# A change to a kernel

A Trainium2 kernel in raw Bass. Each change is traced through the code before it is run; then its result is given, and at the end why.

## The inputs

From the reference program:

~~~python
D_MODEL = 1024
BATCH = 1
SEQ = 256
DEPTH = 2
CTX_LEN = 256
GRID_W = 64
HEAD_DIM = 64
SSM_WIDTH = 512
SSM_GROUP = 16
SSM_GROUPS = SSM_WIDTH // SSM_GROUP
SSM_STATE = 64
DT_MIN = 0.001
DT_MAX = 0.1
GQA_HEADS = 8
GQA_KV_HEADS = 2
GQA_WIDTH = GQA_HEADS * HEAD_DIM
GQA_KV_WIDTH = GQA_KV_HEADS * HEAD_DIM
NA_HEADS = 8
NA_WIDTH = NA_HEADS * HEAD_DIM
NA_WIN_H = 8
NA_WIN_W = 16
Q_BLOCK = 128
ROPE_BASE = 10000.0
N_BRANCH = 3
IN_WIDTHS = (SSM_WIDTH, GQA_WIDTH, GQA_KV_WIDTH, GQA_KV_WIDTH, NA_WIDTH, NA_WIDTH, NA_WIDTH, N_BRANCH * D_MODEL)
IN_WIDTH = sum(IN_WIDTHS)
N_EXPERTS = 16
N_EXPERT_GROUPS = 4
EXPERTS_PER_GROUP = N_EXPERTS // N_EXPERT_GROUPS
TOP_K = 2
EXPERT_FF = 512
NORM_EPS = 1e-6
kernel_name = "hybrid_s5_gqa_natten_moe_dit"
~~~

The reference program's inputs, by name, type and shape:

~~~text
x: float32 [1, 256, 1024]
c: float32 [1, 1024]
ctx: float32 [1, 256, 1024]
c_ctx: float32 [1024]
w_mod: float32 [2, 1024, 6144]
b_mod: float32 [2, 6144]
norm1_g: float32 [2, 1024]
norm2_g: float32 [2, 1024]
w_in: float32 [2, 1024, 5888]
ssm_lam_re: float32 [2, 2, 32, 64]
ssm_lam_im: float32 [2, 2, 32, 64]
ssm_log_dt: float32 [2, 2, 32]
ssm_b_re: float32 [2, 2, 32, 64, 16]
ssm_b_im: float32 [2, 2, 32, 64, 16]
ssm_c_re: float32 [2, 2, 32, 16, 64]
ssm_c_im: float32 [2, 2, 32, 16, 64]
ssm_d: float32 [2, 512]
ssm_w_glu: float32 [2, 512, 512]
gqa_q_norm_g: float32 [2, 64]
gqa_k_norm_g: float32 [2, 64]
na_rpb: float32 [2, 8, 15, 31]
w_branch: float32 [2, 3, 512, 1024]
w_out: float32 [2, 1024, 1024]
router_w: float32 [1024, 16]
router_b: float32 [16]
moe_w_gate: float32 [2, 16, 1024, 512]
moe_w_up: float32 [2, 16, 1024, 512]
moe_w_down: float32 [2, 16, 512, 1024]
final_norm_g: float32 [1024]
~~~

## The kernel

This version passes the check below. Parts that the changes do not touch are left out, as marked.

~~~python
import math
from contextlib import ExitStack
import numpy as np
import concourse.bass as bass
from concourse import mybir
F32 = mybir.dt.float32
ALU = mybir.AluOpType
ACT = mybir.ActivationFunctionType
AX = mybir.AxisListType
P = 128
D = 1024
KD = D // P
CTX, LAT = 256, 256
NTOK = CTX + LAT
LAYERS = 2
GRID_W = 64
GRID_H = LAT // GRID_W
HD = 64
HEADS = 8
WID = 512
KW = WID // P
WIN_W = 16
RPB_ROWS, RPB_COLS = 15, 31
RPB_PAD = 2 * GRID_W - 1
NGRP, GRP, NST = 32, 16, 64
STEP = P // GRP
NCH = NTOK // STEP
NCC = CTX // STEP
GQ = 4
NQ = NGRP // GQ
# ... lines 31 to 41 left out
MOD1 = 4
# ... lines 43 to 62 left out
CON, N_CON = columns(("ident", P), ("head_mean", P), ("model_mean", P), ("rot", P), ("cos", LAT), ("sin", LAT),
                     ("iota", BS), ("far_cols", GRID_W), ("rw", KD * 32), ("rb", NEXP), ("fg", KD),
# ... lines 65 to 67 left out
TWO_PI_2 = float(np.float32(2 * math.pi - TWO_PI_1))
TWO_PI_3 = 2 * math.pi - TWO_PI_1 - TWO_PI_2
PI_BELOW = 3.1415925
R_FIRST, R_SECOND, R_PICK, R_NONE = 20, 21, 22, 23
R_ROW, R_PART = 1, 4
BANKS = 4
def attention_pairs(layer):
    return [(br, i, q0, CTX if q0 < CTX else NTOK)
            for br in range(2) for i in range(KW) for q0 in range(0 if layer == 0 else CTX, NTOK, P)]
LAG = 3
AHEAD = 2
BRANCHES = (1, 2, 0)
IN_ROUND = {5: 0, 6: 1, 7: 2, 8: 3}
def next_mod(l, q):
    return [IN_ROUND[q]] if l + 1 < LAYERS and q in IN_ROUND else []
def mod_jobs(l, blocks):
    return [(l, kind, n) for n in blocks for kind in ("mr", "mc")]
def projections(l):
    return ([(l, "qa", m) for m in range(KW)] + [(l, "ka"), (l, "va")] + [(l, "kn", m) for m in range(2)] +
            [(l, "vn", m) for m in range(KW)] + [(l, "kn", m) for m in range(2, KW)] +
            [(l, "qn", m) for m in range(KW)])
IN_LOOP = 1 + NQ + 1 + AHEAD
SHARED = (6, 7)
def in_loop(fill, q):
    return fill[IN_LOOP:IN_LOOP + 2] if q == 0 else fill[IN_LOOP + 1 + q:IN_LOOP + 2 + q]
def mix_order():
    order = [("gate", hf, b, m) for hf in range(2) for b in BRANCHES for m in range(KW)]
    return order[:KW] + [("glu", m) for m in range(KW)] + order[KW:]
def slot_steps(l):
    fill = projections(l)
    mod = lambda of, n: [((of, "mr", n, half), [("mod", of, n, half)]) for half in range(2)]
    def projected(job):
        _, kind, m = (*job, 0)[:3]
        if kind in ("ka", "va"):
            return [(job, [("kv", 0)])]
        return [(job, [("vn", 0), ("vn", 1)] if kind == "vn" else [(kind, m // 2)])]
    steps = []
    if l == 0:
        for n in range(MOD1):
            steps += mod(0, n)
    steps += [((l, "u", m), [("u", m // 2)]) for m in range(KW)]
    for job in fill[:IN_LOOP]:
        steps += projected(job)
    for q in range(NQ + 1):
        for n in next_mod(l, q):
            steps += mod(l + 1, n)
        for job in in_loop(fill, q):
            steps += projected(job)
        if q < NQ:
            steps += mod(l, MOD1 + q)
    for kind, *at in mix_order():
        if kind == "glu":
            steps.append(((l, "glu", *at), [("glu", 0)]))
        else:
            hf, b, m = at
            steps += [((l, "gate", hf, b, m), [("gate", hf, b, m // 2)]), ((l, "br", hf, b, m), [("br", hf, b)])]
    steps += [((l, "wo", m), [("wo", m // 2)]) for m in range(KD)]
    return steps + [((l, "ms2"), [])]
def slot_tables(l):
    steps = slot_steps(l)
    last = {name: i for i, (_, names) in enumerate(steps) for name in names}
    at = {name: i for i, name in enumerate(dict.fromkeys(n for _, names in steps for n in names))}
    order, done, release = list(at), 0, {}
    for i, (job, names) in enumerate(steps):
        n = done
        while n < len(order) and last[order[n]] < i:
            n += 1
        release[job], done = n - done, n
        assert all(at[name] < done + RING for name in names), job
    assert done == len(order)
    return at, release
# ... lines 139 to 146 stand in the diff
    return counts
ON_SP = 4
def tile_jobs():
    names = []
    for l in range(LAYERS):
        names += [(l, "ms1"), (l, "ms1_sum")] if l == 0 else [(l, "ms1")]
        if l == 0:
            names += mod_jobs(0, range(MOD1))
        names += [(l, "u", m) for m in range(KW)]
        fill = projections(l)
        names.append(fill[0])
        for q in range(NQ + 1):
            names += [(l, "wt", q, 0), (l, "wt", q, 1)] if q < NQ else []
            names += [(l, "st", q - 1)] if q else []
            names += fill[1 + q:2 + q] if q < NQ - 1 else []
        names += fill[NQ:IN_LOOP]
        for q in range(NQ + 1):
            names += [(l, "z", q, 0), (l, "z", q, 1)] if q < NQ else []
            late = [(l, "mc", MOD1 + q - 1)] if q else []
            late += [(l + 1, "mr", n) for n in next_mod(l, q)]
            out = [(l, "y", q - 1), (l, "yb", q - 1)] if q else []
            names += out + late if q < NQ else late + out
            names += [(l, "qk_ms", q)] if q <= KW else []
            names += [(l + 1, "mc", n) for n in next_mod(l, q)]
            names += in_loop(fill, q)
            names += [(l, "mr", MOD1 + q)] if q < NQ else []
            names += [(l, "rope", q)] if q <= KW else []
        n_pairs = len(attention_pairs(l))
        for u in range(n_pairs + LAG + 1):
            names += [(l, "sc", u, 0), (l, "sc", u, 1)] if u < n_pairs else []
        for kind, *at in mix_order():
            names += [(l, "glu", *at)] if kind == "glu" else [(l, "gate", *at), (l, "br", *at)]
        names += [(l, "wo", m) for m in range(KD)]
        names += [(l, "ms2"), (l, "ms2_sum"), (l, "rt"), (l, "rt_sum")]
        names += [(l, "ht", t, n) for t in range(0 if l == 0 else CTX // P, NTOK // P) for n in range(2)]
        names += [(l, "rank")]
    names.append((LAYERS, "ms1"))
    return {n: i for i, n in enumerate(names)}
JOB = tile_jobs()
AT, RELEASE = zip(*(slot_tables(l) for l in range(LAYERS)))
N_STATIC = [len(at) for at in AT]
FIRST = [sum(N_STATIC[k] + NEXP * RING for k in range(l)) for l in range(LAYERS)]
USED = [sum(N_STATIC[:l]) for l in range(LAYERS)]
class Link:
    def __init__(self, eng, sem):
        self.eng, self.sem, self.n = eng, sem, 0
    def __call__(self, ins, more=0):
        self.n += 1
        ins.then_inc(self.sem, 1)
        self.eng.wait_ge(self.sem, self.n + more)
def spread(ap, axis, n):
    v = ap.unsqueeze(axis)
    shape = list(v.shape)
    shape[axis] = n
    return v.broadcast_to(shape)
def backbone(nc, xT, wpack, misc, ssm, dskip, rpb, const, outT):
    ctx = ExitStack()
    with ctx:
        def sb(name, shape):
            return ctx.enter_context(nc.sbuf_tensor(name, shape, F32))
        def sem(name):
            return ctx.enter_context(nc.semaphore(name))
        def sems(name, n):
            return [sem(f"{name}{i}") for i in range(n)]
        u_dram = nc.dram_tensor("u_scratch", [STEP, KW, P, NCH], F32, kind="Internal").ap()
        y_dram = nc.dram_tensor("y_scratch", [STEP, KW, P, NCH], F32, kind="Internal").ap()
        sorted_in = nc.dram_tensor("sorted_in", [MAXBLK * BS, D], F32, kind="Internal").ap()
        sorted_out = nc.dram_tensor("sorted_out", [MAXBLK * BS, D], F32, kind="Internal").ap()
        x = sb("x", [P, KD, NTOK])
        h = sb("h", [P, KD, NTOK])
# ... lines 217 to 239 left out
        arena = sb("arena", [P, ARENA])
# ... lines 241 to 275 left out
        bias, a4 = cut(a3, [2, HEADS, GRID_H, GRID_W])
        probs, a5 = cut(a4, [LAG + 1, 2, NTOK])
        pt, a5 = cut(a5, [2, 2, NTOK // P, P])
        yt, a5 = cut(a5, [KW, STEP * NCH])
# ... lines 280 to 335 left out
        u_out, ug_in, y_out, y_in = sem("u_out"), sem("ug_in"), sem("y_out"), sem("y_in")
        wm_done, carried = sem("wm_done"), sem("carried")
        trig_in, trig_out = sem("trig_in"), sem("trig_out")
        cp_other = sem("cp_other")
        pow_done, cp_done, zd_done, tm_in = sem("pow_done"), sem("cp_done"), sem("zd_done"), sem("tm_in")
        qsq_done, qnorm_done, rope_done = sem("qsq_done"), sem("qnorm_done"), sem("rope_done")
        bias_in = sem("bias_in")
        max_done, inv_done, prob_done = sem("max_done"), sem("inv_done"), sem("prob_done")
        gelu_done, glu_done, mix_done = sem("gelu_done"), sem("glu_done"), sem("mix_done")
        re_done, chosen, route_done = sem("re_done"), sem("chosen"), sem("route_done")
        twin_in, rest_in = sems("twin_in", RING), sems("rest_in", RING)
        spread_out, filled, hot_done = sem("spread_out"), sem("filled"), sem("hot_done")
        first_full, first_done = sem("first_full"), sem("first_done")
        per_block = lambda name: [sem(f"{name}_{l}") for l in range(LAYERS)]
        hrow_in, hrow_ready = per_block("hrow_in"), per_block("hrow_ready")
        turned_in, hsT_done = per_block("turned_in"), per_block("hsT_done")
        gu_full, sg_done, hid_done = per_block("gu_full"), per_block("sg_done"), per_block("hid_done")
        turned_hid, hidT_done = per_block("turned_hid"), per_block("hidT_done")
        down_full, y_taken, rows_out = per_block("down_full"), per_block("y_taken"), per_block("rows_out")
        row_full, place_step, share_step = sem("row_full"), sem("place_step"), sem("share_step")
        share_done, sum_done = sem("share_done"), sem("sum_done")
        diag_done, spread_full, rows_built = sem("diag_done"), sem("spread_full"), sem("rows_built")
        rows_in = sems("rows_in", NTOK // P)
        half_sum, pair_sum, turned_sum, moe_done = (
            sem("half_sum"), sem("pair_sum"), sem("turned_sum"), sem("moe_done"))
        fin_done, stored = sem("fin_done"), sem("stored")
        def c(name):
            return con[:, CON[name]]
        def s_(name):
            return sm[:, SSM[name]]
        def bank(job):
            return tile_ps[:, JOB[job] % BANKS, :]
        def wait_full(eng, job, beyond=0):
            n = JOB[job]
            eng.wait_ge(tile_full[n % BANKS], n // BANKS + 1 + beyond)
        def wait_taken(eng, job, beyond=0):
            n = JOB[job]
            eng.wait_ge(tile_free[n % BANKS], n // BANKS + 1 + beyond)
        def wait_bank(pe, job, beyond=0):
            n = JOB[job]
            if n >= BANKS:
                pe.wait_ge(tile_free[n % BANKS], n // BANKS + beyond)
        def full(job, ins):
            ins.then_inc(tile_full[JOB[job] % BANKS], 1)
        def free(job, ins):
            ins.then_inc(tile_free[JOB[job] % BANKS], 1)
        def static_loads(l, p):
            return (N_STATIC[l] - 1 - p) // RING + 1
        def loads_before(l, p):
            return sum(static_loads(k, p) + ON_RING for k in range(l))
        def before(eng, e):
            return eng.value_load(tab[0:1, e:e + 1], min_val=min(e, 1) * e, max_val=MAXBLK - 1)
        def shelf_slots(l, e):
            return (ring_slots, twin, rest_of[l])[shelf(e)[0]]
        def shelf_in(l, e, n):
            on, turn = shelf(e)
            if on == 0:
                return slot_in[n], 16 * (loads_before(l, n) + static_loads(l, n) + turn + 1)
            per_layer = sum(shelf(k)[0] == on for k in range(NEXP))
            return (twin_in, rest_in)[on - 1][n], 16 * (l * per_layer + turn + 1)
        ring_slots = [ring[:, n, :] for n in range(RING)]
        const_dram = const
        pairs = [attention_pairs(l) for l in range(LAYERS)]
        mod_order = [(k[0], k[2]) for k in JOB if k[1:2] == ("mr",)]
        n_before = [0, len(pairs[0])]
        sq_before = [0, KD, 2 * KD, (2 + NTOK // P) * KD, (3 + NTOK // P) * KD]
        n_spread = [2 * NTOK // P, 2 * NTOK // P + 2 * LAT // P]
        block = ctx.enter_context(nc.Block())
        @block.sync
        def _(sp):
            sp.dma_start(con[:], const_dram).then_inc(const_in, 16)
            sp.dma_start(mis[:], misc.rearrange("l p n -> p l n")).then_inc(const_in, 16)
            sp.dma_start(x[:], xT.rearrange("(k p) n -> p k n", p=P)).then_inc(const_in, 16)
# ... lines 409 to 414 stand in the diff
                    sp.wait_ge(down_full[l - 1], before(sp, NEXP - SHELVES) * 2)
                for n in range(RING):
                    load(ring[:, n, :], slot_in[n], first + n)
                at = RING
                def next_slots(to):
                    for n in range(at, to):
                        sp.wait_ge(slot_used, base + n - RING + 1)
                        load(ring[:, n % RING, :], slot_in[n % RING], first + n)
# ... lines 423 to 434 stand in the diff
                sp.wait_ge(glu_done, (l + 1) * KW)
                for n in range(RING):
                    load(twin[n], twin_in[n], first + n_static + RING + n)
                for n in range(N_EARLY[l]):
                    load(rest_of[l][n], rest_in[n], first + n_static + 2 * RING + n)
                for n in range(RING):
                    held = (n_static - 1 - n) // RING * RING + n
                    sp.wait_ge(slot_used, base + held + 1)
                    load(ring[:, n, :], slot_in[n], first + n_static + n)
                wait_full(sp, (l, "wo", KD - 1))
                for n in range(N_EARLY[l], N_READY[l]):
                    load(rest_of[l][n], rest_in[n], first + n_static + 2 * RING + n)
                if N_READY[l] < RING:
                    sp.wait_ge(spread_out, 16 * n_spread[l])
                    sp.wait_ge(hrow_ready[l], 2)
                    for n in range(N_READY[l], RING):
                        load(rest_of[l][n], rest_in[n], first + n_static + 2 * RING + n)
                sp.wait_ge(route_done, l + 1)
                for e in range(SHELVES, NEXP):
                    last = before(sp, e - 1 if e == NEXP - 1 else e - SHELVES + 1)
                    for n in range(RING):
                        if n == 0:
                            sp.wait_ge(gu_full[l], last * GU_STEPS[l])
                        if n == 4:
                            sp.wait_ge(down_full[l], last * DOWN_STEPS[l])
                        load(shelf_slots(l, e)[n], shelf_in(l, e, n)[0], first + n_static + e * RING + n)
            for m in range(KD):
                sp.wait_ge(fin_done, m + 1)
                sp.dma_start(outT[m * P:(m + 1) * P, :], h[:, m, CTX:]).then_inc(stored, 16)
            sp.wait_ge(stored, 16 * KD)
        @block.tensor
        def _(pe):
            def mm(out, lhsT, rhs, start=True, stop=True):
                return nc.tensor.matmul(out, lhsT, rhs, start=start, stop=stop)
            def slot(l, name, parts=KD):
                n = AT[l][name]
                pe.wait_ge(slot_in[n % RING], 16 * (loads_before(l, n % RING) + n // RING + 1))
                return ring[:, n % RING, :].rearrange("p (k n) -> p k n", k=parts)
            def begin_job(job, ins, l=None):
                n = RELEASE[job[0] if l is None else l].get(job, 0)
                if n:
                    ins.then_inc(slot_used, n)
            def product(job, terms, out=None, begin=True, end=True):
                if begin:
                    wait_bank(pe, job)
                out = bank(job) if out is None else out
                for k, (lhsT, rhs) in enumerate(terms):
                    ins = mm(out, lhsT, rhs, k == 0, k == len(terms) - 1)
                    if k == 0 and begin:
                        begin_job(job, ins)
                if end:
                    full(job, ins)
            def mean_square(job, total, nn, c0):
                wait_bank(pe, job)
                for k in range(KD):
                    pe.wait_ge(sq_done, sq_before[nn] + k + 1)
                    g = k % 4
                    ins = mm(bank(job)[32 * g:32 * g + 32, c0:], c("thirty"), h[:, k, c0:], k < 4, k >= 4)
                    if k == 0 and job[0] < LAYERS:
                        begin_job(job, ins)
                full(job, ins)
                wait_bank(pe, total)
                wait_taken(pe, job)
                full(total, mm(bank(total)[:, c0:], c("model_mean"), qsq[:, c0:]))
            def warm(n):
                for _ in range(n):
                    mm(out_ps[:, 0, :], c("ident"), con[:, 0:512])
            def project(job, w, m, src, c0):
                product(job, [(w[:, k, m * P:(m + 1) * P], src[:, k, c0:]) for k in range(w.shape[1])],
                        bank(job)[:, c0:])
            def modulation(l, n, during):
                job = (l, "mr", n)
# ... lines 507 to 515 left out
            def modulation_columns(l, n):
                wait_taken(pe, (l, "mr", n))
# ... lines 518 to 522 left out
            def projection(job, c0):
                l, kind, m = (*job, 0)[:3]
                if kind in ("qa", "qn", "kn"):
                    project(job, slot(l, (kind, m // 2)), m % 2, h, 0 if kind == "kn" else c0)
                elif kind == "ka":
                    project(job, slot(l, ("kv", 0)), 0, h, 0)
                elif kind == "va":
# ... lines 530 to 619 left out
            for l in range(LAYERS):
# ... lines 621 to 623 left out
                else:
                    mean_square((0, "ms1"), (0, "ms1_sum"), 0, 0)
                    for n in range(MOD1):
# ... lines 627 to 642 left out
                fill = projections(l)
                projection(fill[0], c0)
                for q in range(NQ + 1):
# ... lines 646 to 666 left out
                    if q < NQ - 1:
                        projection(fill[1 + q], c0)
                for job in fill[NQ:IN_LOOP]:
                    projection(job, c0)
                def late_modulation(q):
                    modulation_columns(l, MOD1 + q - 1)
                    for n in next_mod(l, q):
                        modulation(l + 1, n, l)
                lower, upper = slice(0, NST), slice(NST, P)
                for q in range(NQ + 1):
# ... lines 677 to 692 left out
                    if q:
                        o = q - 1
                        fwd, bwd = (l, "y", o), (l, "yb", o)
# ... lines 696 to 717 left out
                    for n in next_mod(l, q):
                        modulation_columns(l + 1, n)
                    for job in in_loop(fill, q):
                        projection(job, c0)
                    if q < NQ:
                        modulation(l, MOD1 + q, l)
# ... lines 724 to 729 left out
                for m in range(KW):
                    for kind in ("qn", "kn", "vn"):
                        wait_taken(pe, (l, kind, m))
# ... lines 733 to 767 left out
                for kind, *at in mix_order():
                    if kind == "glu":
# ... lines 770 to 775 left out
                    project((l, "gate", hf, b, m), slot(l, ("gate", hf, b, m // 2)), m % 2, h, c0)
# ... lines 777 to 832 left out
                if l:
                    experts_on_chip(l)
                    break
# ... lines 836 to 895 left out
                    now = after
                warm(13)
                job = (l + 1, "ms1")
                def tile_mean_square(n):
                    t = slice(tiles[n] * P, (tiles[n] + 1) * P)
                    for k in range(KD):
                        pe.wait_ge(sq_done, sq_before[2 * l + 2] + n * KD + k + 1)
                        ins = mm(bank(job)[:, t], c("model_mean"), h[:, k, t], k == 0, k == KD - 1)
                    return ins
                wait_bank(pe, job)
                for n, t in enumerate(tiles):
                    at = l * NTOK // P + n
                    pe.wait_ge(pair_sum, at + 1)
                    if n >= 2:
                        pe.wait_ge(moe_done, (l * NTOK // P + n - 1) * KD)
                    for k in range(KD):
                        ins = nc.tensor.transpose((turn_ps, out_ps)[n % 2][:, k // 4, k % 4 * P:(k % 4 + 1) * P],
                                                  pair_rows[1][t][:, k * P:(k + 1) * P], c("ident"))
                    ins.then_inc(turned_sum, 1)
                    if n:
                        tile_mean_square(n - 1)
                full(job, tile_mean_square(len(tiles) - 1))
        @block.scalar
        def _(act):
            A = nc.scalar.activation
            link = Link(act, act_link)
            def copy(job, out, src):
                wait_full(act, job)
                free(job, nc.scalar.copy(out, src))
            def squares(nn, c0, ready):
                for k in range(KD):
                    ready(k)
                    A(h[:, k, c0:], x[:, k, c0:], ACT.Square).then_inc(sq_done, 1)
            def root(job, c0):
                wait_full(act, job)
                free(job, A(rstd[:, c0:], bank(job)[:, c0:], ACT.Sqrt, bias=c("eps")))
            def modulate(nn, which, c0):
                for k in range(KD):
                    act.wait_ge(hx_done, nn * KD + k + 1)
                    for s in range(c0 // CTX, 1 if c0 == 0 and k % 2 else 2):
                        ins = A(h[:, k, s * CTX:(s + 1) * CTX], h[:, k, s * CTX:(s + 1) * CTX], ACT.Identity,
                                scale=amuls[:, nn // 2, which, k, s:s + 1],
                                bias=mods[:, nn // 2, 3 * which, k, s:s + 1])
                    ins.then_inc(h_done, 1)
            def copy_rows(l, n):
                at = mod_order.index((l, n))
                if at:
                    wait_full(act, (*mod_order[at - 1][:1], "mc", mod_order[at - 1][1]))
                copy((l, "mr", n), mrow[:], bank((l, "mr", n)))
            def copy_projection(job, c0):
                l, kind, m = (*job, 0)[:3]
                if kind == "qa":
                    copy(job, qa[:, m, c0:], bank(job)[:, c0:])
                elif kind == "ka":
                    copy(job, ka[:], bank(job))
                elif kind == "va":
                    copy(job, va[:].rearrange("p t n -> p (t n)"), bank(job))
                elif kind == "qn":
                    wait_full(act, job)
                    free(job, nc.scalar.mul(qn[:, m, c0:], bank(job)[:, c0:], HD ** -0.5))
                elif kind == "kn":
                    copy(job, kn[:, m, :], bank(job))
                else:
                    copy(job, vn[:, m, :], bank(job))
            def time_steps(l):
                act.wait_ge(ssm_in, 32 * (l + 1))
                A(t8[:, 0], s_("ldt"), ACT.Exp).then_inc(trig_out, 1)
            def trigonometry(l):
                act.wait_ge(trig_in, 2 * l + 1)
                A(t8[:, 1], t8[:, 1], ACT.Exp).then_inc(trig_out, 1)
# ... lines 966 to 978 stand in the diff
                if m == 0:
                    for i in range(KW):
                        wait_taken(act, (l, "qa", i))
                    wait_taken(act, (l, "ka"))
                else:
                    wait_full(act, (l, "qk_ms", m - 1))
                A(qsq[:, t:], src, ACT.Square).then_inc(qsq_done, 1)
            def load_ssm(l):
                act.dma_start(sm, ssm[l]).then_inc(ssm_in, 16)
                act.dma_start(dsk.rearrange("p a b -> p (a b)"), dskip[l]).then_inc(ssm_in, 16)
            def experts_on_chip(l):
                def copy_rows_in(r):
                    act.wait_ge(row_full, r + 1)
                    nc.scalar.copy(hrow1, tile_ps[:, 1, 0:256]).then_inc(hrow_ready[l], 1)
                copy_rows_in(0)
                copy_rows_in(1)
                for n, v in enumerate((place_rows, part_rows)):
                    act.wait_ge(spread_full, n + 1)
                    nc.scalar.mul(v, tile_ps[:, 2 + n, :].rearrange("p (j n) -> p j n", j=2), float(D)).then_inc(rows_built, 1)
                with act.Fori(0, before(act, NEXP)) as r:
                    act.wait_ge(gu_full[l], r + 1)
                    A(hid1, tile_ps[2 * BS1:P, 0, 0:256], ACT.Silu).then_inc(sg_done[l], 1)
                    act.wait_ge(turned_hid[l], r + 1)
                    nc.scalar.copy(hidT1.rearrange("p f n -> p (f n)"), tile_ps[:, 2, 0:4 * BS1]).then_inc(hidT_done[l], 1)
                    copy_rows_in(r + 2)
                    act.wait_ge(down_full[l], r + 1)
                    nc.scalar.copy(ysb1, tile_ps[:, 3, 0:256]).then_inc(y_taken[l], 1)
                for k in range(KD):
                    act.wait_ge(moe_done, l * NTOK // P * KD + k + 1)
                    A(h[:, k, CTX:], x[:, k, CTX:], ACT.Square).then_inc(sq_done, 1)
            load_ssm(0)
            act.wait_ge(const_in, 48)
            act.wait_ge(csil_zero, 1)
            A(csil[:, :, 0:2], c("c").rearrange("p (k s) -> p k s", s=2), ACT.Silu).then_inc(csil_done, 1)
            for l in range(LAYERS):
                c0 = 0 if l == 0 else CTX
                if l:
                    load_ssm(l)
                    root((l, "ms1"), 0)
                else:
                    squares(0, 0, lambda k: None)
                    root((0, "ms1_sum"), 0)
                if l == 0:
                    time_steps(l)
                    for n in range(MOD1 - 1):
                        copy_rows(0, n)
                    trigonometry(l)
                    copy_rows(0, MOD1 - 1)
                act.wait_ge(mod_done, 2 * l + 1)
                modulate(2 * l, 0, 0)
                if l:
                    time_steps(l)
                    trigonometry(l)
                for m in range(KW):
                    wait_taken(act, (l, "u", m))
                    act.dma_start(u_dram[:, m].rearrange("j p c -> p j c"),
                                  up[:, m].rearrange("p (j c) -> p j c", j=STEP)).then_inc(u_out, 16)
                act.wait_ge(u_out, 16 * KW * (l + 1))
                act.dma_start(ug, u_dram.rearrange("j t (a g) c -> (j t a) g c", g=NGRP)).then_inc(ug_in, 16)
                fill = projections(l)
                copy_projection(fill[0], c0)
                for q in range(NQ + 1):
                    for r in range(2 if q < NQ else 0):
                        job = (l, "wt", q, r)
                        wait_full(act, job)
                        if q:
                            wait_full(act, (l, "st", q - 1))
                        free(job, nc.scalar.copy(wt[:, r].rearrange("p g n -> p (g n)"), bank(job)))
                    if q < NQ - 1:
                        copy_projection(fill[1 + q], c0)
                for job in fill[NQ:IN_LOOP]:
                    copy_projection(job, c0)
                head_squares(l, 0, c0)
                for q in range(NQ + 1):
                    if q < NQ:
                        if q:
                            act.wait_ge(tm_in, 16 * STEP * (l * NQ + q))
                        job = (l, "z", q, 0)
                        copy(job, zs[:, :, (STEP - 1) * GRP:], bank(job)[0:GRP].rearrange("p (g n) -> p g n", g=GQ))
                        act.wait_ge(zd_done, 2 * (l * NQ + q + 1))
                        if q >= 2:
                            wait_full(act, (l, "y", q - 2))
                        for j in range(STEP - ON_SP):
                            a = (STEP - 1 - j) * GRP
                            act.dma_start(tm[j * GRP:(j + 1) * GRP, q % 2], zs[:, :, a:a + P]).then_inc(tm_in, 16)
                    if q == NQ:
                        for n in next_mod(l, q):
                            copy_rows(l + 1, n)
                    if q < NQ:
                        for n in next_mod(l, q):
                            copy_rows(l + 1, n)
                    if q <= KW:
                        root((l, "qk_ms", q), c0 if q < KW else 0)
                        if q < KW:
                            head_squares(l, q + 1, c0)
                    for job in in_loop(fill, q):
                        copy_projection(job, c0)
                    if q < NQ:
                        copy_rows(l, MOD1 + q)
                for q in range(NQ):
                    wait_taken(act, (l, "y", q))
                    wait_taken(act, (l, "yb", q))
                act.dma_start(y_dram.rearrange("j t (a g) c -> (j t a) g c", g=NGRP), ug).then_inc(y_out, 16)
                us = pairs[l]
                for n in range(len(us) + LAG + 2):
                    if n < len(us):
                        N, nk = n_before[l] + n, us[n][3]
                        for half in range(2):
                            act.wait_ge(max_done, 2 * N + half + 1)
                            if N > LAG:
                                act.wait_ge(turn_full[half], N - LAG)
                            at = 2 * N % 64 + half
                            free((l, "sc", n, half),
                                 A(probs[:, N % (LAG + 1), half, 0:nk], bank((l, "sc", n, half))[:, 0:nk], ACT.Exp,
                                   bias=smx[:, 0, at:at + 1], accum_out=smx[:, 1, at:at + 1]))
                    if LAG <= n < len(us) + LAG:
                        N, nk = n_before[l] + n - LAG, us[n - LAG][3]
# ... lines 1096 to 1113 stand in the diff
                for t in range(KW):
                    src = yt[:, t].rearrange("p (j c) -> p c j", j=STEP)[:, c0 // STEP:, :]
                    A(z[:, t, c0:].rearrange("p (c j) -> p c j", j=STEP), src, ACT.Gelu_apprx_tanh)\
                        .then_inc(gelu_done, 1)
                act.wait_ge(gelu_done, (l + 1) * KW)
                order = mix_order()
                for n, (kind, *at) in enumerate(order):
                    if n >= 2:
                        last, *used = order[n - 2]
                        if last == "glu":
                            act.wait_ge(glu_done, l * KW + used[0] + 1)
                        else:
                            wait_taken(act, (l, "br", *used))
                    job = (l, kind, *at)
                    wait_full(act, job)
                    free(job, A(sig[:, n % 2, c0:], bank(job)[:, c0:], ACT.Sigmoid))
                squares(2 * l + 1, c0, lambda k: wait_taken(act, (l, "wo", k)))
                root((l, "ms2_sum"), c0)
                modulate(2 * l + 1, 1, c0)
                wait_taken(act, (l, "rt_sum"))
                A(rt[:, 3, c0 // P:], rt[:, 2, c0 // P:], ACT.Exp).then_inc(re_done, 1)
                for t in range(c0 // P, NTOK // P):
                    for n in range(2):
                        copy((l, "ht", t, n), ht[:, t - c0 // P, n * 512:(n + 1) * 512], bank((l, "ht", t, n)))
                if l:
                    experts_on_chip(l)
                    break
                act.wait_ge(first_full, 2 * l + 1)
                nc.scalar.copy(hrow[:, 512:D], first_bank[0][BS:P]).then_inc(first_done, 1)
                act.wait_ge(first_full, 2 * l + 2)
                act.wait_ge(turned_in[l], 1)
                nc.scalar.copy(hrow[:, 512:D], first_bank[1][BS:P]).then_inc(hrow_ready[l], 1)
                act.wait_ge(route_done, l + 1)
                act.wait_ge(filled, 32)
                with act.Fori(0, before(act, NEXP)) as r:
                    for half in range(2):
                        act.wait_ge(gu_full[l], r * 4 + (2 * half + 2))
                        A(hid[:, half * 256:(half + 1) * 256], gu_bank[half][BS:P], ACT.Silu).then_inc(sg_done[l], 1)
                    for half in range(2):
                        act.wait_ge(turned_hid[l], r * 2 + (half + 1))
                        nc.scalar.copy(hidT[:, 2 * half:2 * half + 2].rearrange("p k n -> p (k n)"), hid_bank[half])\
                            .then_inc(hidT_done[l], 1)
                    act.wait_ge(rows_out[l], r * 32 + 32)
                    act.wait_ge(down_full[l], r * 2 + 2)
                    nc.scalar.copy(ysb, y_bank).then_inc(y_taken[l], 1)
                    act.wait_ge(y_taken[l], r + 2)
                    for n in range(2):
                        act.dma_start(sorted_out[bass.ds(r * BS, BS)][:, n * 512:(n + 1) * 512],
                                      ysb[n * BS:(n + 1) * BS]).then_inc(rows_out[l], 16)
                def tile_squares(n):
                    t = slice(c0 + n * P, c0 + (n + 1) * P)
                    for k in range(KD):
                        act.wait_ge(moe_done, (l * NTOK // P + n) * KD + k + 1)
                        A(h[:, k, t], x[:, k, t], ACT.Square).then_inc(sq_done, 1)
                for n, t in enumerate(range(c0 // P, NTOK // P)):
                    act.wait_ge(rows_in[t], 32 * (l + 1 if t >= CTX // P else 1))
                    nc.scalar.mul(pair_rows[0][t], pair_rows[0][t], rt[:, R_PART, t, 0:1]).then_inc(half_sum, 1)
                    if n:
                        tile_squares(n - 1)
                tile_squares((NTOK - c0) // P - 1)
            root((LAYERS, "ms1"), CTX)
        def into_steps(dve, link, l, q):
            job = (l, "st", q)
            gs = slice(q * GQ, (q + 1) * GQ)
            v = bank(job).rearrange("p (r g b j) -> p r g b j", r=2, g=GQ, b=NB)
            wait_full(dve, job)
            half = NB // 2
            dve.tensor_copy(st[0:NST, 1:, :, gs].rearrange("p j r g b -> p r g b j"), v[0:NST])
            for a in (slice(0, half), slice(half, NB)):
                for r in range(2):
# ... lines 1184 to 1186 left out
        def _(dve):
# ... lines 1188 to 1468 left out
            def modulation_block(l, n):
# ... lines 1470 to 1474 left out
                for last, which, since in ((MOD1 - 1, 0, 0), (NMOD - 1, 1, MOD1)):
# ... lines 1476 to 1482 left out
            for l in range(LAYERS):
# ... lines 1484 to 1494 left out
                if l == 0:
                    for n in range(MOD1):
# ... lines 1497 to 1530 left out
                for q in range(NQ + 1):
# ... lines 1532 to 1537 left out
                    if q == NQ:
                        modulation_block(l, MOD1 + q - 1)
                    if q:
                        o = q - 1
                        fwd, bwd = (l, "y", o), (l, "yb", o)
# ... lines 1543 to 1548 left out
                    if 0 < q < NQ:
                        modulation_block(l, MOD1 + q - 1)
                    for n in next_mod(l, q):
# ... lines 1552 to 1571 left out
                for n in range(len(us) + LAG + 1):
                    if n < len(us):
                        br, i, q0, nk = us[n]
                        N = n_before[l] + n
                        for half in range(2):
                            job = (l, "sc", n, half)
                            wait_full(dve, job)
                            if br == 1 and q0 >= CTX:
                                v = bank(job)[:, CTX:NTOK]
                                b = bias[:, (q0 - CTX) // P, 2 * i + half].rearrange("p r c -> p (r c)")
# ... lines 1582 to 1596 left out
                    if 0 <= part < 2:
                        dve.wait_ge(bias_in, 16 * GRID_H * (l + 1))
                        for h2 in range(0, HEADS, 2):
                            b = bias[:, part, h2:h2 + 2]
                            b = b.rearrange("p h r c -> p (h r) c")
                            link(TT(b, b, spread(c("far_cols"), 1, 2 * GRID_H), ALU.add))
                mixed = 4 * KW * l
                for n, (kind, *at) in enumerate(mix_order()):
                    s = sig[:, n % 2, c0:]
                    if kind == "glu":
# ... lines 1607 to 1612 left out
                    wait_taken(dve, (l, "gate", hf, b, m))
# ... lines 1614 to 1641 left out
                if l:
                    experts_on_chip(l)
                    break
# ... lines 1645 to 1681 left out
        def _(pool):
# ... lines 1683 to 1694 left out
            for l in range(LAYERS):
# ... lines 1696 to 1700 left out
                for q in range(NQ):
                    gs = slice(q * GQ, (q + 1) * GQ)
                    if q >= 2:
                        wait_full(pool, (l, "yb", q - 2))
# ... lines 1705 to 1734 left out
                if l:
# ... lines 1736 to 1745 left out
                    break
                pool.wait_ge(filled, 32)
                pool.wait_ge(route_done, l + 1)
                for t in tiles:
                    for n in range(2):
                        wait_taken(pool, (l, "ht", t, n))
                    for j in range(2):
                        pool.indirect_dma_start(sorted_in, bass.IndirectOffsetOnAxis(ap=rows[:, j, t:t + 1], axis=0),
# ... lines 1754 to 1756 left out
                with pool.Fori(2, n_blocks + 1) as r:
                    pool.wait_ge(turned_in[l], r)
                    pool.dma_start(hrow, sorted_in[bass.ds(r * BS, BS)]).then_inc(hrow_in[l], 16)
# ... lines 1760 to 1763 left out
                for t in tiles:
                    for j in range(2):
                        pool.indirect_dma_start(pair_rows[j][t], None, sorted_out,
                                                bass.IndirectOffsetOnAxis(ap=rows[:, j, t:t + 1], axis=0))\
                            .then_inc(rows_in[t], 16)
def constants(c, c_ctx, router_w, router_b, final_norm_g):
# ... lines 1770 to 1782 left out
    ang = np.stack([(t // GRID_W).astype(np.float32)[:, None] * inv, (t % GRID_W).astype(np.float32)[:, None] * inv])
# ... lines 1784 to 1787 left out
    cq = np.arange(P)[:, None] % GRID_W
    ck = np.arange(GRID_W)[None]
    first = np.clip(cq - WIN_W // 2, 0, GRID_W - WIN_W)
# ... lines 1791 to 1806 left out
def pack_weights(w_mod, w_in, ssm_w_glu, w_branch, w_out, moe_w_gate, moe_w_up, moe_w_down):
# ... lines 1808 to 1819 left out
    for l in range(LAYERS):
# ... lines 1821 to 1827 left out
        for kind, *at in AT[l]:
            if kind == "mod":
                of, n, half = at
                slots.append(mods[of][2 * n + half])
            elif kind == "gate":
                hf, b, m = at
                slots.append(gates[b][2 * hf + m])
            elif kind == "br":
                hf, b = at
                slots.append(branch[b][hf])
            else:
                slots.append(parts[kind][at[0]])
# ... lines 1840 to 1844 left out
def kernel(x, c, ctx, c_ctx, w_mod, b_mod, norm1_g, norm2_g, w_in,
# ... lines 1846 to 1869 left out
    rpb = np.zeros((LAYERS, HEADS, RPB_ROWS, RPB_PAD), f32)
    side = (RPB_PAD - RPB_COLS) // 2
    rpb[..., side:side + RPB_COLS] = na_rpb
    near = np.stack([rpb[:, :, RPB_ROWS // 2 - r:RPB_ROWS // 2 - r + GRID_H] for r in range(GRID_H)], 1)
    lay["rpb"] = np.repeat(near[..., None, :], GRID_W, -2)
# ... lines 1875 to 1877 left out
    for name, a in lay.items():
        arrays[f"in_{name}"] = np.ascontiguousarray(a)
        args.append(nc.dram_tensor(f"in_{name}", a.shape, F32, kind="ExternalInput").ap())
    args.append(nc.dram_tensor("outT", (D, LAT), F32, kind="ExternalOutput").ap())
# ... lines 1882 to 1884 left out
~~~

## The check

Each version is built for the chip and then run in the instruction-level simulator with its race detector on. The run must end, and the outputs must be finite and agree with the reference within bounds. A version can fail by a data race, a semaphore race, a deadlock, NaN or inf, wrong values, a read of memory that it has not written, or a refusal by the build. The simulator fills memory that was never written with NaN and refuses most reads of bytes that still belong to an earlier tile.

## Change 1, to the kernel above

~~~diff
--- before.py
+++ after.py
@@ -139,8 +139,8 @@
 def used_before_round(l):
     fill, counts, done, q = projections(l), [], 0, 0
     for job, _ in slot_steps(l):
-        while q < NQ and (job[1:] in [("mr", n, 0) for n in [MOD1 + q]] or
-                          job in in_loop(fill, q) or (job[0] == l + 1 and job[2] in next_mod(l, q))):
+        while q <= NQ and (job[1:] in [("mr", n, 0) for n in [MOD1 + q]] or job[1] == "gate" or
+                           job in in_loop(fill, q) or (job[0] == l + 1 and job[2] in next_mod(l, q))):
             counts.append(done)
             q += 1
         done += RELEASE[l].get(job, 0)
@@ -409,6 +409,13 @@
             def load(dst, arrived, n):
                 src = wpack[n].rearrange("p (k n) -> p k n", k=dst.shape[1]) if len(dst.shape) == 3 else wpack[n] if isinstance(n, int) else wpack[bass.ds(n, 1)].rearrange("a p n -> (a p) n")
                 sp.dma_start(dst, src).then_inc(arrived, 16)
+            def load_bias(l, r):
+                line = (l * GRID_H + r) * HEADS * GRID_H
+                sp.dma_start(
+                    bias[(r % 2) * GRID_W:(r % 2 + 1) * GRID_W, r // 2].rearrange("p h r c -> p (h r) c"),
+                    bass.AP(tensor=rpb.tensor, offset=line * GRID_W * RPB_PAD + GRID_W - 1,
+                            ap=[[RPB_PAD - 1, GRID_W], [GRID_W * RPB_PAD, HEADS * GRID_H], [1, GRID_W]]))\
+                    .then_inc(bias_in, 16)
             for l in range(LAYERS):
                 first, n_static, base = FIRST[l], N_STATIC[l], USED[l]
                 if l:
@@ -423,12 +430,22 @@
                     return to
                 for q, used in enumerate(used_before_round(l)):
                     at = next_slots(min(used + RING, n_static))
+                    if q == NQ:
+                        break
                     sp.wait_ge(zd_done, 2 * (l * NQ + q + 1))
                     if q >= 2:
                         wait_full(sp, (l, "y", q - 2))
                     for j in range(STEP - ON_SP, STEP):
                         a = (STEP - 1 - j) * GRP
                         sp.dma_start(tm[j * GRP:(j + 1) * GRP, q % 2], zs[:, :, a:a + P]).then_inc(tm_in, 16)
+                for kind in ("y", "yb"):
+                    wait_taken(sp, (l, kind, NQ - 1))
+                for r in range(GRID_H):
+                    load_bias(l, r)
+                sp.wait_ge(y_out, 16 * (l + 1))
+                for t in range(KW):
+                    sp.dma_start(yt[:, t].rearrange("p (j c) -> p j c", j=STEP),
+                                 y_dram[:, t].rearrange("j p c -> p j c")).then_inc(y_in, 16)
                 next_slots(n_static)
                 for o in range(2):
                     sp.wait_ge(out_free[o], (l + 1) * KW)
@@ -966,13 +983,6 @@
                 act.wait_ge(trig_in, 2 * l + 2)
                 A(t8[:, 4], t8[:, 2], ACT.Sin).then_inc(trig_out, 1)
                 A(t8[:, 5], t8[:, 2], ACT.Sin, scale=0.5).then_inc(trig_out, 1)
-            def load_bias(l, r):
-                line = (l * GRID_H + r) * HEADS * GRID_H
-                act.dma_start(
-                    bias[(r % 2) * GRID_W:(r % 2 + 1) * GRID_W, r // 2].rearrange("p h r c -> p (h r) c"),
-                    bass.AP(tensor=rpb.tensor, offset=line * GRID_W * RPB_PAD + GRID_W - 1,
-                            ap=[[RPB_PAD - 1, GRID_W], [GRID_W * RPB_PAD, HEADS * GRID_H], [1, GRID_W]]))\
-                    .then_inc(bias_in, 16)
             def head_squares(l, m, c0):
                 t = c0 if m < KW else 0
                 src = qa[:, m, t:] if m < KW else ka[:, t:]
@@ -1096,18 +1106,11 @@
                         act.wait_ge(turn_full[1], N + 1)
                         nc.scalar.copy(pt[:, N % 2, 1, 0:nk // P].rearrange("p t n -> p (t n)"), turn_ps[:, 1, 0:nk])\
                             .then_inc(turn_free[1], 1)
-                    line = n // 2 if l == 0 and n % 2 == 0 else n if l else None
-                    if line in range(GRID_H):
-                        load_bias(l, line)
-                    if line in range(GRID_H, GRID_H + KW):
-                        t = line - GRID_H
-                        act.wait_ge(y_out, 16 * (l + 1))
-                        act.dma_start(yt[:, t].rearrange("p (j c) -> p j c", j=STEP),
-                                      y_dram[:, t].rearrange("j p c -> p j c")).then_inc(y_in, 16)
                     B = n - LAG - 2
                     if B >= 0 and us[B][2] == NTOK - P:
                         br, i = us[B][0:2]
                         O = (l * 2 + br) * KW + i
+                        act.wait_ge(y_out, 16 * (l + 1))
                         act.wait_ge(out_full[O % 2], 2 * (O // 2 + 1))
                         nc.scalar.copy(bo[1 + br][:, i, c0:], out_ps[:, O % 2, c0:]).then_inc(out_free[O % 2], 1)
                 act.wait_ge(y_in, 16 * KW * (l + 1))
~~~

### Trace

1. The hunks in order.
 - `used_before_round`: `q < NQ` becomes `q <= NQ`, and `job[1] == "gate"` is a new trigger, so one more count is returned.
 - SP gains `load_bias(l, r)`, which writes `bias` (arena) from `rpb` and increments `bias_in`.
 - SP's round loop breaks at `q == NQ` after its slot loads. SP then waits for `y` and `yb` of `NQ - 1`, issues the bias loads, waits on `y_out`, and loads `yt` with `y_in`.
 - ACT loses its `load_bias`.
 - ACT's attention loop loses the bias and `yt` loads and one `y_out` wait. It gains a `y_out` wait before the copy into `bo`.

2. The counts are run by hand. `IN_LOOP` is 1+8+1+2 = 12, and `projections` has 4+2+2+4+2+4 = 18 jobs. `in_loop` gives fill[12:14] at q=0, then 14, 15, 16, 17 at q=1..4, and nothing from q=5 on.
 In layer 0, q=5, 6, 7 are counted at `(1, "mr", 0..2, 0)`. `next_mod(0, 8)` is [3], so q=8 is counted at `(1, "mr", 3, 0)`.
 In layer 1, q=7 is counted at `(1, "mr", 11, 0)`, and q=8 matches nothing before the first gate. There are nine counts each, with q=9 ending the `while`. The tuple `(l, "ms2")` is safe, because `job[2]` is read only where `job[0] == l + 1`. The earlier eight counts are unchanged, since no gate precedes them.

3. Can SP now block PE at q=8 by holding back weights? In layer 0 the job order at q=NQ is `late + out`, so PE runs `modulation(1, 3)` before `y(7)`. That needs slots a and a+1 for its two halves.
 All projections ended by q=4, so the in-order release prefix has no old holder. Before `(1,"mr",3,0)` begins, every slot before a-1 is counted; a-1 is released by that job itself. SP therefore loads up to index a-2+RING before its new wait. The expert loads place the down projection from n=4, so RING exceeds 4, and both a and a+1 are present.
 The highest slot wait there is `base + used`. PE posts this with the beginnings of jobs preceding `(1,"mr",3,0)`, none depending on SP's new waits. No cycle arises.

4. Layer 1 at q=8: the count is taken before the first gate's own release. It contains only releases posted through `(1,"mr",11,1)`, at the end of round 7. PE reaches these before `y(7)`. The `tm` transfers for q=7 are already issued by SP before round 8 is entered. After `y(7)`, attention calls no printed weight slot until the gates, so holding `next_slots(n_static)` behind `y_out` is only a delay.

5. Does the wait for `y_out` close a loop? ACT issues that DMA after `copy_rows(1, 3)` and `wait_taken` of all y and yb jobs. Those need the PE work of step 3 and DVE, neither of which waits for `bias_in` or `y_in` at that point. SP passes at 16 in layer 0 and 32 in layer 1. Next, `next_slots` resumes at the kept `at`, since `break` follows its assignment.

6. Bias destination. `GRID_H` is 256/64 = 4, so r=0..3 fill two partition halves by `r // 2` in 0, 1; each is 64 partitions by 32 rows by 64 values. The moved function has the same shapes and offsets, and `rpb` and `bias` are in scope for SP. The four increments give 64, then 128, matching DVE's `16 * GRID_H * (l + 1)`.
 A 64-partition leading dimension gives 16 engines and 128 runs per engine plus completion, far below the Trainium skill's 65,535-descriptor limit on HWDGE.

7. Does SP need the waits that ACT had for q below 7? Before, ACT waited for every y and yb. DVE takes them in the order q=0..7, and SP waits for both q=7 jobs. Their completion covers PE's reads of `tm` for the last round and, through its inputs, the `zs`, `zd` and DMA work. A DVE completion after the earlier takes carries those too. The arena layout itself is left out. ACT's late accesses printed between its last z-round and `load_bias` are `mrow` copies, and no printed line places `mrow` under bias. The old r=0 load also started right after the `ug` output DMA without waiting for `y_out`, though on the same queue, which suggests but does not show that bias needs no order against that read.

8. `yt` starts earlier: formerly n=8, 10, 12, 14 in layer 0 and n=4..7 in layer 1, now before the attention loop may have progressed. Could it hit `probs` or `pt`? `cut` allocates bias, probs, pt and yt successively, so they are disjoint. The read of `ug` and the write of `y_dram` are covered by the full `y_out` count; the Trainium skill's DMA page says only the full increment shows that all data landed. DVE's stores feeding `ug` precede the y takes, which precede the output DMA.

9. The removed ACT wait. Originally `y_out` was waited at n=8 in layer 0, just before the first `bo` copy: B = 8-3-2 = 3, q0 = 384 = NTOK-P. In layer 1 it came at n=4, before B=1 at n=6. If `bo` shares bytes with `ug`, dropping it would race. The new line puts the same threshold directly before every `bo` copy, so that opening closes.
 Did `probs` or `pt` depend on it? Layer 0 had written all four probs buffers and both pt buffers before n=8. Layer 1 wrote probs 0..3 at n=0..3 and pt at n=3 and n=4, the latter before the old wait. They did not rely on it.

10. Reuse in layer 1. ACT waits for `y_in` 64 before GELU and only later, in layer 1, issues the next `y_out` DMA. Thus layer 0's SP reads of `y_dram` are finished, and no layer 1 increment can satisfy layer 0's wait early. `bias_in` increments of layer 1 follow DVE's y takes in layer 1, hence its layer 0 bias waits. The total 128 for `y_in` is unchanged.
 SP's `tile_free` waits use the same bank sequence as all users; PE's bank wait serialises successive increments.

11. Weighing: slot progress, semaphore totals and buffer reuse all close on printed lines. The riskiest new access is SP's early write to arena `bias` and `yt`. It is closed by `wait_taken(sp, (l, kind, NQ - 1))` and `sp.wait_ge(y_out, 16 * (l + 1))`. The remaining doubt is the hidden arena layout. The forecast is a pass.

Verdict before the run: it passes the check (chance of passing: 85 in 100).

### Result

The version passed the check. It also gave the right result on a Trainium2 chip.

## Why change 1 passed

A near version failed with a data race:

~~~text
RaceCondition: Single-core race (core 0)
WRITE(arena) without proper synchronization with prior op READ(arena) that updates y_out to 16, but this WRITE only waited on y_out >= 0. The prior op is SDMA packets on HWDGE queue of Activation (qActDynamicHW) engines 0,1,2,3,4,5,6,7,8,9,10,11,12,13,14,15 (#39 on engine 0).
Prior Instruction I-9118 : ACT DMACopy wait:S[tile_free0]>=31 out=[dt.float32@y_scratch_set:[[2048, 128], [1, 2048]]] in=[dt.float32@arena_set+2144:[[18944, 128], [1, 2048]]] queue=qActDynamicHW mode=Copy oob_is_err=True cce_op=AluOpType.bypass single_packet=False ant_dge_precooked=True  update:S[y_out]+=16
[cut]
~~~

From that version to this one:

~~~diff
--- before.py
+++ after.py
@@ -1111,4 +1111,5 @@
                         br, i = us[B][0:2]
                         O = (l * 2 + br) * KW + i
+                        act.wait_ge(y_out, 16 * (l + 1))
                         act.wait_ge(out_full[O % 2], 2 * (O // 2 + 1))
                         nc.scalar.copy(bo[1 + br][:, i, c0:], out_ps[:, O % 2, c0:]).then_inc(out_free[O % 2], 1)
~~~

The easiest place to break was ACT's copy of attention output into `bo`, which likely shares arena bytes with `ug`. In the kernel before the change, ACT's first `yt` load waited for `y_out`. That wait came at n=8 in layer 0 and n=4 in layer 1, ahead of the first `bo` copies at n=8 (B=3) and n=6 (B=1). In program order it also ordered every later `bo` write after the `ug` read. The change moves the `yt` loads to SP, and SP's own `sp.wait_ge(y_out, 16 * (l + 1))` does nothing for ACT.

The near version lacks only ACT's added wait. Its message names the prior read: I-9118, from the arena at element 2144, 2048 elements (`NGRP` times `NCH`, 32 times 64), into `y_scratch`, which is the `ug` store. The conflicting write "only waited on y_out >= 0". The message cuts off the writer; likely it is the `bo` copy, since the one differing line stands directly ahead of it.

With `act.wait_ge(y_out, 16 * (l + 1))` the copy waits for 16, then 32. The DMA page of the Trainium skill says only the full increment means all of a DMA's data has landed, and the ACT queue's issue order does not replace that wait. SP's `yt` loads are held by SP's own wait, and `bias` by the y and yb takes.

The trace in hindsight. The forecast was right, and step 9 decided it: it found the wait lost with the `yt` loads and the new line at every `bo` copy. Step 11 ranks SP's `bias` and `yt` writes as riskiest, whereas the near run points to the `bo` copy.
Step 7 has two false statements. "are `mrow` copies" omits the two `probs` Exp writes of n=0 that precede the first bias load. "right after the `ug` output DMA" is also wrong: that load followed `max_done` waits for 1 and 2 in layer 0, 65 and 66 in layer 1. It did precede any `y_out` wait.
Steps 5 and 7 rested on DVE lines left out, and steps 7 and 9 on the hidden arena layout. The result settles those doubts for this version.

To carry over. When DMA loads move to another queue, list the waits that leave with them and check which later writes on the old engine they also ordered; here a `y_out` wait for the loads had also protected the `bo` copies.
